# A change to a kernel

A Trainium2 kernel in Tile for eight cores. Each change is traced through the code before it is run; then its result is given, and at the end why.

## The inputs

From the reference program:

~~~python
D_MODEL = 2048
BATCH = 1
SEQ = 1024
DEPTH = 1
D_MIX = D_MODEL
POOL_WIDTH = D_MIX // 2
SSM_WIDTH = D_MIX - POOL_WIDTH
POOL_WINDOWS = (2, 4, 8, 16)
N_POOL_GROUPS = len(POOL_WINDOWS)
POOL_GROUP = POOL_WIDTH // N_POOL_GROUPS
SSM_GROUP = 16
N_SSM_GROUPS = SSM_WIDTH // SSM_GROUP
SSM_STATE = 64
PLE_DIM = 256
EPS = 1e-6
DT_MIN = 1e-3
DT_MAX = 1e-1
A_RE_MAX = -1e-4
kernel_name = "hybrid_pool_s5_parallel_heads"
_drawn_inputs = setup_float32
def setup_float32(seed: int = 0) -> dict:
    key = jax.random.key(0)
    ks = jax.random.split(key, 20)
    f32 = jnp.float32
    n = lambda k, shape, s: jax.random.normal(k, shape, f32) * s
    x = jax.random.normal(ks[0], (BATCH, SEQ, D_MODEL), f32)
    p = jax.random.normal(ks[1], (DEPTH, BATCH, SEQ, PLE_DIM), f32)
    norm_gain = 1.0 + n(ks[2], (DEPTH, D_MODEL), 0.02)
    w_in = n(ks[3], (DEPTH, D_MODEL, 2 * D_MIX), D_MODEL ** -0.5)
    w_pool = n(ks[4], (DEPTH, N_POOL_GROUPS, POOL_GROUP, POOL_GROUP), POOL_GROUP ** -0.5)
    pool_scale = 1.0 + n(ks[5], (DEPTH, POOL_WIDTH), 0.02)
    a_re = -0.5 + n(ks[6], (DEPTH, N_SSM_GROUPS, SSM_STATE), 0.01)
    a_im = (math.pi * jnp.arange(SSM_STATE, dtype=f32))[None, None, :] + n(
        ks[7], (DEPTH, N_SSM_GROUPS, SSM_STATE), 0.01)
    log_dt = jax.random.uniform(ks[8], (DEPTH, N_SSM_GROUPS), f32,
                                math.log(DT_MIN), math.log(DT_MAX))
    b_scale = (2.0 * SSM_GROUP) ** -0.5
    b_re = n(ks[9], (DEPTH, N_SSM_GROUPS, SSM_STATE, SSM_GROUP), b_scale)
    b_im = n(ks[10], (DEPTH, N_SSM_GROUPS, SSM_STATE, SSM_GROUP), b_scale)
    c_scale = SSM_STATE ** -0.5
    c_re = n(ks[11], (DEPTH, N_SSM_GROUPS, SSM_GROUP, SSM_STATE), c_scale)
    c_im = n(ks[12], (DEPTH, N_SSM_GROUPS, SSM_GROUP, SSM_STATE), c_scale)
    d_skip = n(ks[13], (DEPTH, SSM_WIDTH), 1.0)
    w_glu = n(ks[14], (DEPTH, SSM_WIDTH, 2 * SSM_WIDTH), SSM_WIDTH ** -0.5)
    w_out = n(ks[15], (DEPTH, D_MIX, D_MODEL), D_MIX ** -0.5)
    w_ple = n(ks[16], (DEPTH, PLE_DIM, D_MODEL), PLE_DIM ** -0.5)
    w_ple_gate = n(ks[17], (DEPTH, D_MODEL, D_MODEL), D_MODEL ** -0.5)
    final_gain = 1.0 + n(ks[18], (D_MODEL,), 0.02)
    return {"x": x, "p": p, "norm_gain": norm_gain, "w_in": w_in, "w_pool": w_pool,
            "pool_scale": pool_scale, "a_re": a_re, "a_im": a_im, "log_dt": log_dt,
            "b_re": b_re, "b_im": b_im, "c_re": c_re, "c_im": c_im, "d_skip": d_skip,
            "w_glu": w_glu, "w_out": w_out, "w_ple": w_ple, "w_ple_gate": w_ple_gate,
            "final_gain": final_gain}
def setup_float32(seed=0):
    import zlib
    import numpy as np
    out = dict(_drawn_inputs(seed))
    spreads = {}
    factors = {'norm_gain': 5.666,
     'pool_scale': 22.026,
     'a_re': 64.0,
     'a_im': 41.92,
     'log_dt': 42.184,
     'b_re': 58.896,
     'b_im': 58.88,
     'c_re': 59.28,
     'c_im': 58.264,
     'final_gain': 8.054,
     'p': 7.946,
     'w_ple': 7.938,
     'w_ple_gate': 8.0}
    for name, (base, spread) in spreads.items():
        noise = np.random.default_rng([zlib.crc32(name.encode()), seed]).standard_normal(out[name].shape)
        drawn = base * np.exp(spread * noise) if base else spread * noise
        out[name] = __import__('jax').numpy.asarray(drawn.astype(out[name].dtype))
    for name, factor in factors.items():
        out[name] = (out[name] * factor).astype(out[name].dtype)
    return out
def setup_inputs():
    return {k: jnp.asarray(v).astype(jnp.bfloat16) for k, v in setup_float32(0).items()}
~~~

## The kernel

This version passes the check below.

~~~python
import math
import numpy as np
from concourse import mybir, bass
from concourse.masks import make_identity
from concourse.libnrt import CoreAddress, get_dma_mask_from_physical, logical_to_physical_core_id
BF = mybir.dt.bfloat16
F32 = mybir.dt.float32
ACT = mybir.ActivationFunctionType
OP = mybir.AluOpType
RG = [list(range(8))]
ALL8 = ("core_a", "core_b", "hbm")
P = 128
MAGIC = 12582912.0
TWO_PI = 2.0 * math.pi
def input_shard_spec():
    return {
        "x": (None, ALL8, None),
        "p": (None, None, ALL8, None),
        "w_pool": (None, ("core_a", "core_b"), None, "hbm"),
        "pool_scale": (None, ALL8),
        "a_re": (None, ALL8, None),
        "a_im": (None, ALL8, None),
        "log_dt": (None, ALL8),
        "b_re": (None, ALL8, None, None),
        "b_im": (None, ALL8, None, None),
        "c_re": (None, ALL8, None, None),
        "c_im": (None, ALL8, None, None),
        "d_skip": (None, ALL8),
        "w_out": (None, None, ALL8),
        "w_ple": (None, None, ALL8),
        "w_ple_gate": (None, None, ALL8),
        "final_gain": (ALL8,),
    }
KEEP = {"w_ssm", "w_sg", "w_pg", "w_gl", "w_pe", "w_g", "w_p", "E1", "E2", "WV", "WS", "TB", "cosR", "sinR", "dec",
        "fg", "tab", "psc_raw", "ident", "mhalf", "F1", "Rk", "dk", "id16", "wpl", "p_sb", "us", "ut", "U", "zb", "zc", "xT0", "xT1", "sgs"}
def _core_table():
    t = np.zeros((8, 32), np.float32)
    for r in range(8):
        w = 2 << (r // 2)
        t[r, 0] = 1.0 / w
        for i in range(16):
            t[r, 1 + i] = w / min(i + 1, w)
    return t
def _split(v):
    c1 = np.float32(np.frombuffer(np.uint32(np.float32(v).view(np.uint32) & 0xFFFF0000).tobytes(), np.float32)[0])
    r = v - float(c1)
    c2 = np.float32(np.frombuffer(np.uint32(np.float32(r).view(np.uint32) & 0xFFFF0000).tobytes(), np.float32)[0])
    c3 = np.float32(r - float(c2))
    return float(c1), float(c2), float(c3)
def kernel(tc, ins, outs):
    nc = tc.nc
    out = outs[0]
    V, S, G, T, D = nc.vector, nc.scalar, nc.gpsimd, nc.tensor, nc.sync
    from contextlib import ExitStack
    with ExitStack() as es, ExitStack() as es2, ExitStack() as es3:
        pool = es.enter_context(tc.tile_pool(name="sb", bufs=1))
        ps = es.enter_context(tc.tile_pool(name="ps", bufs=1, space=bass.MemoryType.PSUM))
        cur = [pool]
        def sb(shape, dt, name, **kw):
            return (cur[0] if name not in KEEP else pool).tile(shape, dt, name=name, **kw)
        def acc(name):
            return ps.tile([P, 1024], F32, name=name, tag="acc", bufs=2)
        def sm(name, shape=None, dt=F32):
            return ps.tile(shape or [P, 512], dt, name=name, tag="sm", bufs=4)
        hn = [sb([P, 8, 512], BF, f"hn{q}") for q in range(4)]
        pT = sb([P, 2, 8, 128], BF, "pT")
        xc = sb([P, 8, 256], BF, "xc")
        gall = [sb([P, 8, 8, 128], BF, "gall")]
        yaall = [sb([P, 8, 512], BF, f"yaall{h}") for h in range(2)]
        yball = [sb([P, 8, 512], BF, f"yball{h}") for h in range(2)]
        u_ex = sb([P, 1024], BF, "u_ex")
        hall = hn
        fin = [yaall[0], yball[0], yaall[1], yball[1]]
        fsa = sb([P, 4, 9, 2], F32, "fsa")
        fsm = [fsa[:, q] for q in range(4)]
        shared = [*hn, pT, xc, *gall, *yaall, *yball, fsa, u_ex]
        early = ExitStack()
        cur[0] = early.enter_context(tc.tile_pool(name="early", bufs=1))
        es2.enter_context(tc.manual_schedule())
        V.memset(fsa[:], 1.0)
        V.memset(fsa[:, :, 8, :], 1e-6)
        SYNC = mybir.DependencyInfo(mybir.DependencyClass.Sync, mybir.DependencyReason.DATA)
        x_sb = sb([P, 2048], BF, "x_sb")
        for lo, hi in ((0, 1280), (1280, 2048)):
            D.dma_start(out=x_sb[:, lo:hi], in_=ins["x"][0, :, lo:hi])
        ident = sb([P, P], BF, "ident")
        make_identity(nc, ident[:])
        mhalf = sb([P, 1], F32, "mhalf")
        G.memset(mhalf[:], -0.5)
        cc = es3.enter_context(tc.collective(replica_groups=RG, shared_outs=[t[:] for t in shared], sems=25))
        sems = list(cc.sems)
        one = sb([P, 1], F32, "one")
        V.memset(one[:], 1.0)
        dummy = sb([P, 1], F32, "dummy")
        S.activation(dummy[:], one[:], ACT.Exp)
        pidS = D.partition_id()
        w_in = ins["w_in"]
        def wslice(pid, blk, n, lo=0, nk=16):
            return w_in[0, lo * P:(lo + nk) * P, bass.ds(pid * 128 + blk * 1024, n)].rearrange("(k p) c -> p k c", p=P)
        ldt = sb([P, 8], BF, "ldt")
        S.dma_start(out=ldt[:], in_=ins["log_dt"][0, :].partition_broadcast(P))
        a_raw = sb([8, 2, 2, 64], BF, "a_raw")
        for i, nm in enumerate(("a_re", "a_im")):
            S.dma_start(out=a_raw[:, i, :, :], in_=ins[nm][0, :, :].unsqueeze(1).to_broadcast([8, 2, 64]))
        gn_raw = sb([16, 128], BF, "gn_raw")
        S.dma_start(out=gn_raw[:], in_=ins["norm_gain"][0, :].rearrange("(k p) -> k p", p=P))
        w_ssm = sb([P, 16, 128], BF, "w_ssm", tag="wB")
        w_sg = sb([P, 16, 128], BF, "w_sg")
        def wload(w, blk, lo, n, after=None):
            ld = D.dma_start(out=w[:, lo:lo + n], in_=wslice(pidS, blk, 128, lo=lo, nk=n))
            if after is not None:
                tc.add_manual_dep(ld.ins, after.ins.name, SYNC)
        wload(w_ssm, 2, 0, 8)
        wload(w_sg, 3, 0, 8)
        c_raw = sb([P, 2, 2, 64], BF, "c_raw")
        b_raw = sb([P, 2, 8, 16], BF, "b_raw")
        for i, nm in enumerate(("c_re", "c_im")):
            D.dma_start(out=c_raw[:, i, :, :], in_=ins[nm][0, :, :, :].rearrange("g c n -> (g c) n").unsqueeze(1).to_broadcast([P, 2, 64]))
        for i, nm in enumerate(("b_re", "b_im")):
            for h in range(2):
                D.dma_start(out=b_raw[h * 64:(h + 1) * 64, i, :, :], in_=ins[nm][0, :, :, :].rearrange("g n c -> n g c"))
        dsk = sb([16, 8], BF, "dsk")
        D.dma_start(out=dsk[:], in_=ins["d_skip"][0, :].rearrange("(g c) -> c g", c=16))
        id16 = sb([16, 16], F32, "id16")
        TB = sb([P, 8, 128], BF, "TB")
        def bcast(dst, src, sem, pat="R p f -> S p R f", a2a=False, wait=True, **kw):
            k = {"rearrange": pat} if a2a else {"repeat": pat}
            return cc.remote_dma_broadcast_einops(dst, src, remote_sem=sem, **k, **kw)
        ss = sb([P, 5], F32, "ss")
        V.memset(ss[:, 4:5], 1e-6)
        junk = sb([P, 640], BF, "junk", tag="ta")
        junk2 = sb([P, 640], BF, "junk2", tag="tb")
        dt = sb([P, 8], F32, "dt")
        r2048 = 1.0 / math.sqrt(2048.0)
        for i, lo, n in ((0, 0, 640), (2, 1280, 384)):
            S.activation(junk[:, 0:n], x_sb[:, lo:lo + n], ACT.Square, scale=r2048, accum_out=ss[:, i:i + 1])
            half = x_sb[:, lo + n:lo + 2 * n]
            V.scalar_tensor_tensor(junk2[:, 0:n], half, 1.0 / 2048, half, OP.mult, OP.mult, accum_out=ss[:, i + 1:i + 2])
        S.activation(dt[:], ldt[:], ACT.Exp)
        aps = sm("aps", [P, 2, 8], BF)
        for i in range(2):
            T.transpose(aps[:, i, :], a_raw[:, i, :, :].rearrange("g h n -> g (h n)"), ident[:8, :8])
        a_s = acc("a_s")
        def warm(n):
            for _ in range(n):
                T.matmul(a_s[:, 0:512], lhsT=ident[:], rhs=x_sb[:, 0:512], start=True, stop=True)
        ms = sb([P, 1], F32, "ms")
        V.reduce_sum(ms[:], ss[:], axis=mybir.AxisListType.X)
        rstd = sb([P, 1], F32, "rstd")
        G.tensor_tensor(rstd[:], ms[:], mhalf[:], OP.pow)
        tau = sb([P, 4, 8, 9], F32, "tau")
        G.iota(tau[:], [[0, 4], [0, 8], [1, 9]], base=0, channel_multiplier=0, allow_small_or_imprecise_dtypes=True)
        kio = sb([P, 8, 128], F32, "kio", tag="tc")
        G.iota(kio[:], [[0, 8], [1, 128]], base=0, channel_multiplier=0, allow_small_or_imprecise_dtypes=True)
        lam_re = sb([P, 8], F32, "lam_re")
        lam_im = sb([P, 8], F32, "lam_im")
        V.tensor_scalar(lam_re[:], aps[:, 0, :], -1e-4, None, OP.min)
        V.tensor_copy(lam_im[:], aps[:, 1, :])
        Ad = sb([P, 8], F32, "Ad")
        ang = sb([P, 8], F32, "ang")
        V.tensor_mul(Ad[:], lam_re[:], dt[:])
        V.tensor_mul(ang[:], lam_im[:], dt[:])
        nrd = sb([P, 8], F32, "nrd")
        red = sb([P, 8], F32, "red")
        frac = sb([P, 8], F32, "frac")
        f8 = sb([P, 8], F32, "f8")
        n8 = sb([P, 8], F32, "n8")
        c1, c2, c3 = _split(TWO_PI)
        xn = sb([P, 2048], BF, "xn")
        gain = sb([P, 16], F32, "gain")
        gps = sm("gps", [P, 16], BF)
        T.transpose(gps[:], gn_raw[:], ident[:16, :16])
        xt = []
        ht = [sb([P, 512], BF, f"ht{q}") for q in range(4)]
        def trans(q):
            V.tensor_scalar(xn[:, q * 512:(q + 1) * 512], x_sb[:, q * 512:(q + 1) * 512], rstd[:, 0:1], None, OP.mult)
            if q == 0:
                V.tensor_copy(gain[:], gps[:])
            w = 2 if q == 0 else 4
            tp = [sm(f"xt{q}{c}", [P, w, 128], BF) for c in range(4 // w)]
            for i in range(4):
                kt = q * 4 + i
                T.transpose(tp[i // w][:, i % w, :], xn[:, kt * 128:(kt + 1) * 128], ident[:])
            xt.append(tp)
        def evac(q, lo=0, n=4):
            if q % 2 == 0:
                return V.tensor_mul(ht[q][:, lo * 128:(lo + n) * 128].rearrange("p (i t) -> p i t", i=n), xt[q][lo // n][:],
                                    gain[:, q * 4 + lo:q * 4 + lo + n].unsqueeze(2).to_broadcast([P, n, 128]))
            for i in range(4):
                r = S.activation(ht[q][:, i * 128:(i + 1) * 128], xt[q][0][:, i, :], ACT.Copy, scale=gain[:, q * 4 + i:q * 4 + i + 1])
            return r
        def send(q, sem=None, sl=slice(0, 512)):
            sem = sems[q] if sem is None else sem
            inc = bcast(hn[q][:, :, sl], ht[q][:, sl], sem)
            cc.wait_inc(sem, inc, acquire=[hn[q][:, :, sl]])
        warm(3)
        trans(0)
        trans(1)
        warm(2)
        evac(0, 0, 2)
        send(0, sems[21], slice(0, 256))
        ev0 = evac(0, 2, 2)
        send(0, sems[0], slice(256, 512))
        trans(2)
        trans(3)
        ev1 = evac(1)
        V.tensor_scalar(nrd[:], ang[:], 1.0 / TWO_PI, MAGIC, OP.mult, OP.add)
        V.tensor_scalar(nrd[:], nrd[:], MAGIC, None, OP.subtract)
        V.scalar_tensor_tensor(red[:], nrd[:], -c1, ang[:], OP.mult, OP.add)
        V.scalar_tensor_tensor(red[:], nrd[:], -c2, red[:], OP.mult, OP.add)
        V.scalar_tensor_tensor(red[:], nrd[:], -c3, red[:], OP.mult, OP.add)
        V.tensor_scalar(frac[:], red[:], 1.0 / TWO_PI, None, OP.mult)
        mg_in = sb([P, 8, 9], F32, "mg_in")
        V.tensor_mul(mg_in[:], tau[:, 0, :, :], Ad[:].unsqueeze(2).to_broadcast([P, 8, 9]))
        V.tensor_scalar(f8[:], frac[:], 8.0, None, OP.mult)
        V.tensor_scalar(n8[:], f8[:], MAGIC, MAGIC, OP.add, OP.subtract)
        V.tensor_sub(f8[:], f8[:], n8[:])
        mag = sb([P, 8, 9], F32, "mag")
        S.activation(mag[:], mg_in[:], ACT.Exp)
        S.activation(dummy[:], mag[:, 0, 0:1], ACT.Silu)
        send(1, sems[1], slice(0, 256))
        send(1, sems[23], slice(256, 512))
        ev2 = evac(2)
        send(2, sems[2], slice(0, 256))
        send(2, sems[24], slice(256, 512))
        ev3 = evac(3)
        G.tensor_mul(kio[:], kio[:], f8[:].unsqueeze(2).to_broadcast([P, 8, 128]))
        send(3, sems[3], slice(0, 256))
        send(3, sems[20], slice(256, 512))
        inc = bcast(xc[:], x_sb[:], sems[5], "R p (S c) -> S p R c", a2a=True)
        cc.wait_inc(sems[5], inc, acquire=[xc[:]])
        kr = sb([P, 8, 128], F32, "kr", tag="td")
        cps = sm("cps", [P, 2, 128], BF)
        for i in range(2):
            T.transpose(cps[:, i, :], c_raw[:, i].rearrange("p h n -> p (h n)"), ident[:])
        cT = sb([P, 2, 8, 16], F32, "cT")
        wload(w_ssm, 2, 8, 4, ev0)
        wload(w_sg, 3, 8, 4, ev1)
        wload(w_ssm, 2, 12, 4, ev2)
        wload(w_sg, 3, 12, 4, ev3)
        def proj(dst, w, q, tiles=range(4)):
            for h in range(2):
                for i in tiles:
                    kt = q * 4 + i
                    m = T.matmul(dst[:, h * 512:(h + 1) * 512], lhsT=w[:, kt, :],
                                 rhs=hn[q][:, 4 * h:4 * h + 4, i * 128:(i + 1) * 128],
                                 start=(kt == 0), stop=(kt == 15))
            return m
        a_g = acc("a_g")
        ph = sb([P, 4], F32, "ph")
        for i, (lo, hi) in enumerate(((0.25, 0.5), (0.5, 0.75), (0.25, 0.0), (0.5, 0.25))):
            V.memset(ph[0:64, i:i + 1], lo)
            V.memset(ph[64:128, i:i + 1], hi)
        th1 = sb([P, 2, 8], F32, "th1")
        th2 = sb([P, 2, 8], F32, "th2")
        V.tensor_scalar(th1[:, 0], frac[:], 0.25, None, OP.add)
        V.tensor_copy(th1[:, 1], frac[:])
        V.tensor_scalar(th2[:], th1[:], MAGIC, MAGIC, OP.add, OP.subtract)
        V.tensor_sub(th1[:], th1[:], th2[:])
        sc = sb([P, 2, 8], F32, "sc")
        S.activation(sc[:], th1[:], ACT.Sin, scale=6.283185)
        tt = sb([P, 4, 8, 9], F32, "tt")
        t2 = sb([P, 4, 8, 9], F32, "t2")
        V.tensor_mul(tt[:], tau[:], frac[:].unsqueeze(1).unsqueeze(3).to_broadcast([P, 4, 8, 9]))
        V.tensor_add(tt[:], tt[:], ph[:].unsqueeze(2).unsqueeze(3).to_broadcast([P, 4, 8, 9]))
        V.tensor_scalar(t2[:], tt[:], MAGIC, MAGIC, OP.add, OP.subtract)
        V.tensor_sub(tt[:], tt[:], t2[:])
        cs4 = sb([P, 4, 8, 9], F32, "cs4")
        S.activation(cs4[:], tt[:], ACT.Sin, scale=6.283185)
        nre = sb([P, 8], F32, "nre")
        nim = sb([P, 8], F32, "nim")
        den = sb([P, 8], F32, "den")
        tq = sb([P, 8], F32, "tq")
        tr = sb([P, 8], F32, "tr")
        qre = sb([P, 8], F32, "qre")
        qim = sb([P, 8], F32, "qim")
        V.tensor_mul(den[:], lam_re[:], lam_re[:])
        V.tensor_mul(tq[:], lam_im[:], lam_im[:])
        V.tensor_mul(nre[:], sc[:, 0], mag[:, :, 1])
        V.tensor_mul(nim[:], sc[:, 1], mag[:, :, 1])
        V.tensor_add(den[:], den[:], tq[:])
        V.tensor_scalar(nre[:], nre[:], 1.0, None, OP.subtract)
        V.reciprocal(den[:], den[:])
        V.tensor_mul(qre[:], nre[:], lam_re[:])
        V.tensor_mul(tq[:], nim[:], lam_im[:])
        V.tensor_mul(qim[:], nim[:], lam_re[:])
        V.tensor_mul(tr[:], nre[:], lam_im[:])
        V.tensor_add(qre[:], qre[:], tq[:])
        V.tensor_sub(qim[:], qim[:], tr[:])
        V.tensor_mul(qre[:], qre[:], den[:])
        V.tensor_mul(qim[:], qim[:], den[:])
        V.tensor_mul(cs4[:], cs4[:], mag[:].unsqueeze(1).to_broadcast([P, 4, 8, 9]))
        Y1 = sb([P, 8, 8], F32, "Y1")
        Y2 = sb([P, 8, 8], F32, "Y2")
        ty = sb([P, 8, 8], F32, "ty")
        tz = sb([P, 8, 8], F32, "tz")
        qreb = qre[:].unsqueeze(2).to_broadcast([P, 8, 8])
        qimb = qim[:].unsqueeze(2).to_broadcast([P, 8, 8])
        V.tensor_mul(Y1[:], cs4[:, 2, :, 0:8], qreb)
        V.tensor_mul(ty[:], cs4[:, 3, :, 0:8], qimb)
        V.tensor_mul(Y2[:], cs4[:, 3, :, 0:8], qreb)
        V.tensor_mul(tz[:], cs4[:, 2, :, 0:8], qimb)
        V.tensor_add(Y1[:], Y1[:], ty[:])
        V.tensor_sub(Y2[:], Y2[:], tz[:])
        F1 = sb([P, 8, 8, 16], BF, "F1")
        f1a = sb([P, 8, 8, 16], F32, "f1a", tag="ta")
        f1b = sb([P, 8, 8, 16], F32, "f1b", tag="tb")
        for j in range(8):
            V.tensor_mul(f1a[:, :, j, :], b_raw[:, 0], Y1[:, :, 7 - j:8 - j].to_broadcast([P, 8, 16]))
            (V if j < 3 else G).tensor_mul(f1b[:, :, j, :], b_raw[:, 1], Y2[:, :, 7 - j:8 - j].to_broadcast([P, 8, 16]))
        V.tensor_scalar(kr[:], kio[:], MAGIC, MAGIC, OP.add, OP.subtract)
        V.tensor_sub(kio[:], kio[:], kr[:])
        V.tensor_copy(cT[:].rearrange("p i g c -> p i (g c)"), cps[:])
        V.tensor_add(F1[:], f1a[:], f1b[:])
        S.activation(one[:], one[:], ACT.Copy)
        sinR = sb([P, 1024], BF, "sinR")
        cosR = sb([P, 1024], BF, "cosR")
        S.activation(sinR[:], kio[:].rearrange("p g k -> p (g k)"), ACT.Sin, scale=6.283185)
        hpi = sb([P, 1], F32, "hpi")
        V.memset(hpi[:], math.pi / 2)
        S.activation(kr[:], kio[:], ACT.Abs)
        S.activation(cosR[:], kr[:].rearrange("p g k -> p (g k)"), ACT.Sin, scale=-6.283185, bias=hpi[:])
        dec = sb([P, 8, 128], F32, "dec")
        V.tensor_copy(dec[:], mag[:, :, 8:9].to_broadcast([P, 8, 128]))
        V.memset(dec[:, :, 0:1], 0.0)
        warm(1)
        for q in range(3):
            for i in ((0, 1), (2, 3)):
                proj(a_s, w_ssm, q, i)
                m = proj(a_g, w_sg, q, i)
            if q == 1:
                w_p = sb([P, 16, 128], BF, "w_p")
                wload(w_p, 0, 0, 16, m)
                wpl = sb([P, 2, 128], BF, "wpl")
                odd = nc.s_assert_within(pidS & 1, 0, 1)
                for i in range(2):
                    D.dma_start(out=wpl[:, i, :], in_=ins["w_pool"][0, 0, bass.ds(odd * 128 if i == 0 else 128 - odd * 128, 128), :])
                w_pg = sb([P, 16, 128], BF, "w_pg")
                wload(w_pg, 1, 0, 16)
                p_sb = sb([P, 256], BF, "p_sb")
                D.dma_start(out=p_sb[:], in_=ins["p"][0, 0, :, :])
                psc_raw = sb([P, 1], BF, "psc_raw")
                D.dma_start(out=psc_raw[:], in_=ins["pool_scale"][0, :].rearrange("(p o) -> p o", o=1))
                fg = sb([P, 256], BF, "fg")
                D.dma_start(out=fg[:], in_=ins["final_gain"][:].partition_broadcast(P))
        proj(a_s, w_ssm, 3, (0, 1))
        proj(a_g, w_sg, 3, (0, 1))
        proj(a_s, w_ssm, 3, (2, 3))
        w_gl = sb([P, 8, 2, 128], BF, "w_gl", tag="wB")
        for i in range(2):
            D.dma_start(out=w_gl[:, :, i, :], in_=ins["w_glu"][0, :, bass.ds(pidS * 128 + i * 1024, 128)].rearrange("(k p) c -> p k c", p=P))
        w_pe = sb([P, 2, 256], BF, "w_pe")
        D.dma_start(out=w_pe[:], in_=ins["w_ple"][0, :, :].rearrange("(k p) c -> p k c", p=P))
        us = sb([P, 1024], BF, "us", tag="zb")
        S.copy(us[:, 0:512], a_s[:, 0:512])
        S.copy(us[:, 512:1024], a_s[:, 512:1024])
        WV = sb([P, 8, 128], BF, "WV")
        WS = sb([P, 8, 128], BF, "WS")
        wvp = sm("wvp", [P, 8, 128], BF)
        for g in range(8):
            T.transpose(wvp[:, g, :], F1[:, g].rearrange("p j c -> p (j c)"), ident[:])
        S.activation(WV[:], wvp[:], ACT.Copy)
        S.activation(WS[:, :, 0:64], wvp[:, :, 64:128], ACT.Copy)
        S.activation(WS[:, :, 64:128], wvp[:, :, 0:64], ACT.Copy, scale=-1.0)
        proj(a_g, w_sg, 3, (2, 3))
        tk = sm("tk", [P, 8, 128], BF)
        ut = sb([P, 8, 8, 16], BF, "ut", tag="zc")
        for j in range(8):
            T.transpose(tk[:, j, :], us[:, bass.ds(j, 128, 8)], ident[:])
        E1 = sb([P, 8, 9, 16], BF, "E1")
        E2 = sb([P, 8, 9, 16], BF, "E2")
        e1 = sb([P, 8, 9, 16], F32, "e1", tag="ta")
        e2 = sb([P, 8, 9, 16], F32, "e2", tag="tb")
        cre = cT[:, 0].unsqueeze(2).to_broadcast([P, 8, 9, 16])
        cim = cT[:, 1].unsqueeze(2).to_broadcast([P, 8, 9, 16])
        X1 = cs4[:, 0].unsqueeze(3).to_broadcast([P, 8, 9, 16])
        X2 = cs4[:, 1].unsqueeze(3).to_broadcast([P, 8, 9, 16])
        V.tensor_mul(e1[:], cre, X1)
        G.tensor_mul(e2[:], cim, X2)
        e3 = sb([P, 8, 9, 16], F32, "e3", tag="te")
        e4 = sb([P, 8, 9, 16], F32, "e4", tag="tf")
        G.tensor_mul(e4[:], cim, X1)
        V.tensor_add(E1[:], e1[:], e2[:])
        V.tensor_copy(ut[:].rearrange("p g j c -> p j g c"), tk[:].rearrange("p j (g c) -> p j g c", g=8))
        xT = [sb([P, 1024], BF, f"xT{ct}") for ct in range(2)]
        def x_trans(ct):
            xp = sm("xp", [P, 8, 128], BF)
            for R in range(8):
                T.transpose(xp[:, R, :], xc[:, R, ct * 128:(ct + 1) * 128], ident[:])
            S.copy(xT[ct][:].rearrange("p (j k) -> p k j", j=8), xp[:].rearrange("p r (k j) -> p (r k) j", j=8))
        x_trans(0)
        V.tensor_mul(e3[:], cre, X2)
        make_identity(nc, id16[:])
        dkf = sb([16, 8], F32, "dkf")
        dk = sb([16, 8, 16], F32, "dk")
        G.tensor_copy(dkf[:], dsk[:])
        G.tensor_mul(dk[:], id16[:].unsqueeze(1).to_broadcast([16, 8, 16]), dkf[:].unsqueeze(2).to_broadcast([16, 8, 16]))
        up = sm("up", [P, 8, 128], BF)
        for g in range(8):
            T.transpose(up[:, g, :], ut[:, g].rearrange("p j c -> p (j c)"), ident[:])
        U = sb([P, 8, 128], BF, "U")
        V.tensor_copy(U[:], up[:])
        Rk = sb([16, 8, 128], BF, "Rk")
        for hf in range(2):
            kp = sm("kp", [16, 4, 128])
            for g4 in range(4):
                g = hf * 4 + g4
                T.matmul(kp[:, g4, :], lhsT=F1[:, g, 7, :], rhs=E1[:, g, 0:8, :].rearrange("p t c -> p (t c)"), start=True, stop=True)
            gs = slice(hf * 4, hf * 4 + 4)
            V.tensor_add(Rk[:, gs, 0:16], kp[:, :, 0:16], dk[:, gs, :])
            S.copy(Rk[:, gs, 16:128], kp[:, :, 16:128])
        sgs = sb([P, 1024], BF, "sgs")
        for h in range(2):
            S.activation(sgs[:].rearrange("p (j k) -> p k j", j=8)[:, 64 * h:64 * h + 64, :],
                         a_g[:, h * 512:(h + 1) * 512].rearrange("p (k j) -> p k j", j=8), ACT.Silu)
        a_p = acc("a_p")
        proj(a_p, w_p, 0)
        V.tensor_sub(E2[:], e3[:], e4[:])
        G.memset(TB[:], 0.0)
        pidG = G.partition_id()
        tab_d = nc.inline_tensor(_core_table(), name="core_tab")
        tab = sb([P, 32], F32, "tab")
        G.dma_start(out=tab[:], in_=tab_d[bass.ds(pidG, 1), :].squeeze(0).partition_broadcast(P))
        early.close()
        cur[0] = es2.enter_context(tc.tile_pool(name="late", bufs=1, reuse_waits="tile"))
        zb = sb([P, 1024], BF, "zb", tag="zb")
        zc = sb([P, 8, 128], BF, "zc", tag="zc")
        zs = sb([P, 8, 128], BF, "zs")
        m1 = sb([P, 1024], F32, "m1", tag="m1")
        m2 = sb([P, 1040], F32, "m2", tag="m2")
        for h in range(2):
            vp = sm("vp")
            vs = sm("vs")
            for g4 in range(4):
                g = h * 4 + g4
                T.matmul(vp[:, g4 * 128:(g4 + 1) * 128], lhsT=WV[:, g, :], rhs=U[:, g, :], start=True, stop=True)
                T.matmul(vs[:, g4 * 128:(g4 + 1) * 128], lhsT=WS[:, g, :], rhs=U[:, g, :], start=True, stop=True)
            sl = slice(h * 512, (h + 1) * 512)
            V.tensor_mul(m1[:, sl], vp[:], cosR[:, sl])
            V.tensor_mul(m2[:, sl], vs[:], sinR[:, sl])
            V.tensor_add(m1[:, sl], m1[:, sl], m2[:, sl])
            V.tensor_tensor_scan(zb[:, sl], dec[:, 4 * h:4 * h + 4, :].rearrange("p g k -> p (g k)"), m1[:, sl], 0.0, OP.mult, OP.add)
            V.tensor_mul(zc[:, 4 * h:4 * h + 4].rearrange("p g k -> p (g k)"), zb[:, sl], cosR[:, sl])
            (G if h == 0 else V).tensor_mul(zs[:, 4 * h:4 * h + 4].rearrange("p g k -> p (g k)"), zb[:, sl], sinR[:, sl])
        proj(a_p, w_p, 1)
        x_trans(1)
        cs = sb([P, 16 + 1024], F32, "cs", tag="m2")
        ones = sb([P, 1024], BF, "ones")
        G.memset(ones[:], 1.0)
        G.memset(cs[:, 0:16], 0.0)
        proj(a_p, w_p, 2)
        proj(a_p, w_p, 3)
        u_me = sb([P, 1024], BF, "u_me")
        for h in range(2):
            S.copy(u_me[:, h * 512:(h + 1) * 512], a_p[:, h * 512:(h + 1) * 512])
        for arm in tc.SwitchCoreId([mybir.EngineType.Pool], n=128):
            rank = arm.logical % 8
            me = logical_to_physical_core_id(arm.logical, 0)
            mate = logical_to_physical_core_id(arm.logical - rank + (rank ^ 1), 0)
            to = CoreAddress.from_physical(mate)
            cc.remote_dma(u_ex[:], u_me[:], remote_sem=sems[22], pid=to.pnc, routing_id=to.rid, dma_engine_mask=get_dma_mask_from_physical(me, mate))
            cc.wait_inc(sems[22], bin(get_dma_mask_from_physical(mate, me)).count("1"), acquire=[u_ex[:]])
        pp = sm("pp", [P, 2, 128], BF)
        for i in range(2):
            T.transpose(pp[:, i, :], p_sb[:, i * 128:(i + 1) * 128], ident[:])
        pt_s = sb([P, 256], BF, "pt_s")
        S.copy(pt_s[:], pp[:].rearrange("p a b -> p (a b)"))
        inc = bcast(pT[:], pt_s[:].rearrange("p (a t) -> p a t", a=2), sems[4], "R p a t -> S p a R t")
        cc.wait_inc(sems[4], inc, acquire=[pT[:]])
        a_q = acc("a_q")
        proj(a_q, w_pg, 0)
        proj(a_q, w_pg, 1)
        w_g = sb([P, 16, 256], BF, "w_g", tag="wA")
        D.dma_start(out=w_g[:], in_=ins["w_ple_gate"][0, :, :].rearrange("(k p) c -> p k c", p=P))
        for j in range(8):
            D.dma_start(out=TB[j * 16:(j + 1) * 16, :, j * 16:128], in_=Rk[:, :, 0:(8 - j) * 16])
        w_o = sb([P, 16, 256], BF, "w_o", tag="wC")
        D.dma_start(out=w_o[:], in_=ins["w_out"][0, :, :].rearrange("(k p) c -> p k c", p=P))
        tot = []
        def ssm_out(h):
            yp = sm("yp")
            for g4 in range(4):
                g = h * 4 + g4
                b0 = g4 * 128
                T.matmul(yp[:, b0:b0 + 128], lhsT=TB[:, g, :], rhs=U[:, g, :], start=True, stop=False)
                T.matmul(yp[:, b0 + 1:b0 + 128], lhsT=E1[:, g, 1:9, :].rearrange("p t c -> p (t c)"), rhs=zc[:, g, 0:127], start=False, stop=False)
                T.matmul(yp[:, b0 + 1:b0 + 128], lhsT=E2[:, g, 1:9, :].rearrange("p t c -> p (t c)"), rhs=zs[:, g, 0:127], start=False, stop=True)
            for g4 in range(4):
                g = h * 4 + g4
                gl = sb([P, 128], BF, f"gl{g}")
                S.activation(gl[:], yp[:, g4 * 128:g4 * 128 + 128], ACT.Gelu_apprx_tanh)
                tot.append(bcast(gall[0][g * 16:(g + 1) * 16], gl[:].rearrange_multi_partition("(j c) k -> j c k", c=16), sems[6], "R j c k -> S c j R k"))
        ssm_out(0)
        ssm_out(1)
        cc.wait_inc(sems[6], sum(tot), acquire=[t[:] for t in gall])
        a_m = acc("a_m")
        for c, u in enumerate((u_me, u_ex)):
            for h in range(2):
                T.matmul(a_m[:, h * 512:(h + 1) * 512], lhsT=wpl[:, c, :], rhs=u[:, h * 512:(h + 1) * 512], start=(c == 0), stop=(c == 1))
        psc = sb([P, 1], F32, "psc")
        V.tensor_copy(psc[:], psc_raw[:])
        V.tensor_tensor_scan(cs[:, 16:], ones[:], a_m[:], 0.0, OP.mult, OP.add)
        pidV = V.partition_id()
        win = sb([P, 1024], F32, "win", tag="m1")
        V.tensor_sub(win[:], cs[:, 16:], cs[:, bass.ds(nc.s_assert_within(16 - (1 << ((pidV >> 1) + 1)), 0, 14), 1024)])
        V.tensor_mul(win[:, 0:16], win[:, 0:16], tab[:, 1:17])
        V.scalar_tensor_tensor(win[:], win[:], tab[:, 0:1], a_m[:], OP.mult, OP.subtract)
        proj(a_q, w_pg, 2)
        proj(a_q, w_pg, 3)
        pgs = sb([P, 1024], BF, "pgs")
        for h in range(2):
            S.activation(pgs[:, h * 512:(h + 1) * 512], a_q[:, h * 512:(h + 1) * 512], ACT.Silu)
        ya = sb([P, 1024], BF, "ya")
        V.scalar_tensor_tensor(ya[:].rearrange("p (j k) -> p k j", j=8), win[:].rearrange("p (k j) -> p k j", j=8), psc[:, 0:1],
                               pgs[:].rearrange("p (k j) -> p k j", j=8), OP.mult, OP.mult)
        inc = sum(bcast(yaall[h][:], ya[:, h * 512:(h + 1) * 512], sems[7]) for h in range(2))
        cc.wait_inc(sems[7], inc, acquire=[t[:] for t in yaall])
        ple = sb([P, 8, 256], BF, "ple")
        for b in range(0, 8, 2):
            pp_ = sm("plep", [P, 2, 256])
            for i in range(2):
                for k2 in range(2):
                    T.matmul(pp_[:, i, :], lhsT=pT[:, k2].rearrange("p r t -> p (r t)")[:, bass.ds(b + i, 128, 8)], rhs=w_pe[:, k2, :], start=(k2 == 0), stop=(k2 == 1))
            S.activation(ple[:, b:b + 2, :], pp_[:], ACT.Copy, scale=0.5)
        th = sb([P, 1024], F32, "th", tag="m1")
        tg = sb([P, 1040], F32, "tg", tag="m2")
        for h in range(2):
            ag = acc(f"ag{h}")
            for ct in (1, 0):
                for R in range(8):
                    T.matmul(ag[:, ct * 512:ct * 512 + 512], lhsT=w_gl[:, R, ct, :], rhs=gall[0][:, 4 * h:4 * h + 4, R, :],
                             start=(R == 0), stop=(R == 7))
            sl = slice(h * 512, (h + 1) * 512)
            S.activation(th[:, sl], ag[:, 512:1024], ACT.Tanh, scale=0.5)
            V.scalar_tensor_tensor(tg[:, sl], th[:, sl], 1.0, ag[:, 0:512], OP.add, OP.mult)
            yb = sb([P, 512], BF, f"yb{h}")
            V.scalar_tensor_tensor(yb[:], tg[:, sl], 0.5, sgs[:, sl], OP.mult, OP.mult)
            inc = bcast(yball[h][:], yb[:], sems[8 + h])
            cc.wait_inc(sems[8 + h], inc, acquire=[yball[h][:]])
        hnat = sb([P, 8, 256], BF, "hnat")
        hTs = [sb([P, 2, 512], BF, f"hT{h}") for h in range(2)]
        def natural(h, hT):
            hp = sm("hp", [P, 4, 256], BF)
            for b in range(4):
                for ct in range(2):
                    T.transpose(hp[:, b, ct * 128:(ct + 1) * 128], hT[:, ct, b * 128:(b + 1) * 128], ident[:])
            V.tensor_copy(hnat[:, 4 * h:4 * h + 4, :], hp[:])
        for h in range(2):
            hT = hTs[h]
            for ct in range(2):
                o_ = sm(f"ao{h}{ct}")[:]
                for R in range(8):
                    T.matmul(o_, lhsT=w_o[:, R, ct * 128:(ct + 1) * 128], rhs=yaall[h][:, R, :], start=(R == 0), stop=False)
                if h == 1 and ct == 0:
                    natural(0, hTs[0])
                for R in range(8):
                    T.matmul(o_, lhsT=w_o[:, 8 + R, ct * 128:(ct + 1) * 128], rhs=yball[h][:, R, :], start=False, stop=(R == 7))
                V.tensor_add(hT[:, ct, :], o_, xT[ct][:, h * 512:(h + 1) * 512])
            inc = sum(bcast(hall[2 * h + ct][:], hT[:, ct, :], sems[10 + h]) for ct in range(2))
            cc.wait_inc(sems[10 + h], inc, acquire=[hall[2 * h + ct][:] for ct in range(2)])
        pieces = [(b, 1) for b in range(8)]
        def gate(p):
            b0, n = pieces[p]
            fs = sb([P, n, 256], BF, f"fs{p}")
            sqs = sb([P, n], F32, f"sqs{p}")
            gp = sm("gp", [P, 2, 256])
            for i in range(n):
                b = b0 + i
                for R in range(8):
                    for ct in range(2):
                        T.matmul(gp[:, i, :], lhsT=hall[2 * (b // 4) + ct][:, R, (b % 4) * 128:(b % 4 + 1) * 128], rhs=w_g[:, R * 2 + ct, :],
                                 start=(R == 0 and ct == 0), stop=(R == 7 and ct == 1))
            if p == 7:
                v = fin[2][:, 0:1, 256:512]
                G.tensor_scalar(v, v, sts[5][:, 0:1], None, OP.mult)
            t_ = cur[0].tile([P, 1, 256], F32, name="t_", bufs=4)
            S.activation(t_[:, 0:n], gp[:, 0:n], ACT.Tanh, scale=0.5)
            if p == 7:
                finish(5, True)
            V.scalar_tensor_tensor(t_[:, 0:n], t_[:, 0:n], 1.0, ple[:, b0:b0 + n, :], OP.add, OP.mult)
            V.tensor_add(t_[:, 0:n], t_[:, 0:n], hnat[:, b0:b0 + n, :])
            (V if p >= 4 else G).tensor_mul(fs[:], t_[:, 0:n], fg[:].unsqueeze(1).to_broadcast([P, n, 256]))
            j_ = cur[0].tile([P, 256], BF, name="j_", bufs=2)
            for i in range(n):
                S.activation(j_[:], t_[:, i], ACT.Square, scale=r2048, accum_out=sqs[:, i:i + 1])
            q, o = b0 // 2, b0 % 2
            if p == 7:
                finish(5, True, slice(5, 6))
            for arm in tc.SwitchCoreId([mybir.EngineType.Pool], n=128):
                rank = arm.logical % 8
                root = logical_to_physical_core_id(arm.logical - rank, 0)
                to = CoreAddress.from_physical(root)
                masks = [get_dma_mask_from_physical(logical_to_physical_core_id(arm.logical - rank + r, 0), root) for r in range(8)]
                for dst, src in ((fin[q][:, rank, o * 256:(o + n) * 256], fs[:].rearrange("p a b -> p (a b)")), (fsm[q][:, rank, o:o + n], sqs[:])):
                    cc.remote_dma(dst, src, remote_sem=sems[12 + p], pid=to.pnc, routing_id=to.rid, dma_engine_mask=masks[rank])
                if rank == 0:
                    cc.wait_inc(sems[12 + p], 2 * sum(bin(m).count("1") for m in masks),
                                acquire=[fin[q][:, :, o * 256:(o + n) * 256], fsm[q][:, 0:8, o:o + n]])
        sts = {}
        def stats(p):
            b0, n = pieces[p]
            q, o = b0 // 2, b0 % 2
            sts[p] = st = sb([P, n], F32, f"st{p}")
            for i in range(n):
                V.reduce_sum(st[:, i:i + 1], fsm[q][:, :, o + i], axis=mybir.AxisListType.X)
            G.tensor_tensor(st[:], st[:], mhalf[:].to_broadcast([P, n]), OP.pow)
        def finish(p, act, part=None):
            q, o = p // 2, p % 2
            n = 2 if p >= 5 else 0
            v = fin[q][:, :, o * 256:(o + 1) * 256]
            if act:
                r = part or slice(8 - n, 8)
                S.activation(v[:, r], v[:, r], ACT.Copy, scale=sts[p][:, 0:1])
            else:
                for r in ((slice(0, 4), slice(4, 6)) if p == 7 else (slice(1, 5),) if p == 5 else (slice(0, 8 - n),)):
                    V.tensor_scalar(v[:, r], v[:, r], sts[p][:, 0:1], None, OP.mult)
        for p in range(8):
            gate(p)
            if p == 0:
                natural(1, hTs[1])
            if p >= 1:
                stats(p - 1)
            if p >= 2:
                finish(p - 2, False)
        for p in (6, 7):
            if p == 7:
                stats(7)
            finish(p, True)
            finish(p, False)
        for arm in tc.SwitchCoreId([mybir.EngineType.SP], n=128):
            if arm.logical % 8 == 0:
                for b in range(8):
                    for r in (slice(0, 4), slice(4, 8)) if b == 7 else (slice(0, 8),):
                        D.dma_start(out=out[0, bass.ds(b, 128, 8), :].rearrange("k (r c) -> k r c", r=8)[:, r], in_=fin[b // 2][:, r, (b % 2) * 256:(b % 2 + 1) * 256])
~~~

## The check

Each version is built for the chip and then run in the instruction-level simulator with its race detector on. The run must end, and the outputs must be finite and agree with the reference within bounds. A version can fail by a data race, a semaphore race, a deadlock, NaN or inf, wrong values, a read of memory that it has not written, or a refusal by the build. The simulator fills memory that was never written with NaN and refuses most reads of bytes that still belong to an earlier tile. Tile gives a tile its slot at its first write; tiles of one tag take their slots in the order in which the code first writes them, while other ready work may be reordered; a deadlock over slots is found when the kernel is built. The race detector takes semaphore waits and drains, with what follows from them, as order. Queue order serves between TensorE's matmuls and transposes, except in the row-tile case below; on another engine it does not order a compute instruction's write after an earlier compute instruction's read, whatever the distance. It also counts as data races, when nothing orders them, two engines on one PSUM bank and 32-partition quadrant, reads included; two matmuls from different row tiles of one tiling mode into one bank and quadrant; and two Pool instructions in which different Q7 cores both read or both write the same 16 partitions, the cores being counted from each operand's start partition. A wait on an engine's compute instruction covers its earlier compute instructions. Most reads of SBUF or PSUM bytes last written under another tensor's name are refused, padding included.

## Change 1, to the kernel above

~~~diff
--- before.py
+++ after.py
@@ -55,6 +55,7 @@
     with ExitStack() as es, ExitStack() as es2, ExitStack() as es3:
         pool = es.enter_context(tc.tile_pool(name="sb", bufs=1))
         ps = es.enter_context(tc.tile_pool(name="ps", bufs=1, space=bass.MemoryType.PSUM))
+        dpool = es.enter_context(tc.tile_pool(name="dr", bufs=1, space=bass.MemoryType.DRAM))
         cur = [pool]
         def sb(shape, dt, name, **kw):
             return (cur[0] if name not in KEEP else pool).tile(shape, dt, name=name, **kw)
@@ -330,30 +331,37 @@
                 m = proj(a_g, w_sg, q, i)
             if q == 1:
                 w_p = sb([P, 16, 128], BF, "w_p")
-                wload(w_p, 0, 0, 16, m)
+                for c in range(0, 16, 4):
+                    wload(w_p, 0, c, 4, m)
                 wpl = sb([P, 2, 128], BF, "wpl")
                 odd = nc.s_assert_within(pidS & 1, 0, 1)
                 for i in range(2):
                     D.dma_start(out=wpl[:, i, :], in_=ins["w_pool"][0, 0, bass.ds(odd * 128 if i == 0 else 128 - odd * 128, 128), :])
-                w_pg = sb([P, 16, 128], BF, "w_pg")
-                wload(w_pg, 1, 0, 16)
-                p_sb = sb([P, 256], BF, "p_sb")
-                D.dma_start(out=p_sb[:], in_=ins["p"][0, 0, :, :])
-                psc_raw = sb([P, 1], BF, "psc_raw")
-                D.dma_start(out=psc_raw[:], in_=ins["pool_scale"][0, :].rearrange("(p o) -> p o", o=1))
-                fg = sb([P, 256], BF, "fg")
-                D.dma_start(out=fg[:], in_=ins["final_gain"][:].partition_broadcast(P))
         proj(a_s, w_ssm, 3, (0, 1))
         proj(a_g, w_sg, 3, (0, 1))
         proj(a_s, w_ssm, 3, (2, 3))
+        us = sb([P, 1024], BF, "us", tag="zb")
+        for h in range(2):
+            S.copy(us[:].rearrange("p (j k) -> p k j", j=8)[:, 64 * h:64 * h + 64, :],
+                   a_s[:, h * 512:(h + 1) * 512].rearrange("p (k j) -> p k j", j=8))
+        U = sb([P, 8, 128], BF, "U")
+        ud = dpool.tile([P, 8, 128], BF, name="ud")
+        D.dma_start(out=ud[:].rearrange("p j k -> p (j k)"), in_=us[:])
+        for j in range(8):
+            D.dma_start(out=U[j * 16:(j + 1) * 16, :, :], in_=ud[:, j, :].rearrange("(g c) k -> c g k", c=16))
+        w_pg = sb([P, 16, 128], BF, "w_pg")
+        wload(w_pg, 1, 0, 16)
+        p_sb = sb([P, 256], BF, "p_sb")
+        D.dma_start(out=p_sb[:], in_=ins["p"][0, 0, :, :])
+        psc_raw = sb([P, 1], BF, "psc_raw")
+        D.dma_start(out=psc_raw[:], in_=ins["pool_scale"][0, :].rearrange("(p o) -> p o", o=1))
+        fg = sb([P, 256], BF, "fg")
+        D.dma_start(out=fg[:], in_=ins["final_gain"][:].partition_broadcast(P))
         w_gl = sb([P, 8, 2, 128], BF, "w_gl", tag="wB")
         for i in range(2):
             D.dma_start(out=w_gl[:, :, i, :], in_=ins["w_glu"][0, :, bass.ds(pidS * 128 + i * 1024, 128)].rearrange("(k p) c -> p k c", p=P))
         w_pe = sb([P, 2, 256], BF, "w_pe")
         D.dma_start(out=w_pe[:], in_=ins["w_ple"][0, :, :].rearrange("(k p) c -> p k c", p=P))
-        us = sb([P, 1024], BF, "us", tag="zb")
-        S.copy(us[:, 0:512], a_s[:, 0:512])
-        S.copy(us[:, 512:1024], a_s[:, 512:1024])
         WV = sb([P, 8, 128], BF, "WV")
         WS = sb([P, 8, 128], BF, "WS")
         wvp = sm("wvp", [P, 8, 128], BF)
@@ -363,10 +371,6 @@
         S.activation(WS[:, :, 0:64], wvp[:, :, 64:128], ACT.Copy)
         S.activation(WS[:, :, 64:128], wvp[:, :, 0:64], ACT.Copy, scale=-1.0)
         proj(a_g, w_sg, 3, (2, 3))
-        tk = sm("tk", [P, 8, 128], BF)
-        ut = sb([P, 8, 8, 16], BF, "ut", tag="zc")
-        for j in range(8):
-            T.transpose(tk[:, j, :], us[:, bass.ds(j, 128, 8)], ident[:])
         E1 = sb([P, 8, 9, 16], BF, "E1")
         E2 = sb([P, 8, 9, 16], BF, "E2")
         e1 = sb([P, 8, 9, 16], F32, "e1", tag="ta")
@@ -381,7 +385,6 @@
         e4 = sb([P, 8, 9, 16], F32, "e4", tag="tf")
         G.tensor_mul(e4[:], cim, X1)
         V.tensor_add(E1[:], e1[:], e2[:])
-        V.tensor_copy(ut[:].rearrange("p g j c -> p j g c"), tk[:].rearrange("p j (g c) -> p j g c", g=8))
         xT = [sb([P, 1024], BF, f"xT{ct}") for ct in range(2)]
         def x_trans(ct):
             xp = sm("xp", [P, 8, 128], BF)
@@ -395,11 +398,6 @@
         dk = sb([16, 8, 16], F32, "dk")
         G.tensor_copy(dkf[:], dsk[:])
         G.tensor_mul(dk[:], id16[:].unsqueeze(1).to_broadcast([16, 8, 16]), dkf[:].unsqueeze(2).to_broadcast([16, 8, 16]))
-        up = sm("up", [P, 8, 128], BF)
-        for g in range(8):
-            T.transpose(up[:, g, :], ut[:, g].rearrange("p j c -> p (j c)"), ident[:])
-        U = sb([P, 8, 128], BF, "U")
-        V.tensor_copy(U[:], up[:])
         Rk = sb([16, 8, 128], BF, "Rk")
         for hf in range(2):
             kp = sm("kp", [16, 4, 128])
@@ -428,6 +426,13 @@
         zs = sb([P, 8, 128], BF, "zs")
         m1 = sb([P, 1024], F32, "m1", tag="m1")
         m2 = sb([P, 1040], F32, "m2", tag="m2")
+        proj(a_p, w_p, 1)
+        x_trans(1)
+        cs = sb([P, 16 + 1024], F32, "cs", tag="m2")
+        ones = sb([P, 1024], BF, "ones")
+        G.memset(ones[:], 1.0)
+        G.memset(cs[:, 0:16], 0.0)
+        proj(a_p, w_p, 2)
         for h in range(2):
             vp = sm("vp")
             vs = sm("vs")
@@ -442,13 +447,6 @@
             V.tensor_tensor_scan(zb[:, sl], dec[:, 4 * h:4 * h + 4, :].rearrange("p g k -> p (g k)"), m1[:, sl], 0.0, OP.mult, OP.add)
             V.tensor_mul(zc[:, 4 * h:4 * h + 4].rearrange("p g k -> p (g k)"), zb[:, sl], cosR[:, sl])
             (G if h == 0 else V).tensor_mul(zs[:, 4 * h:4 * h + 4].rearrange("p g k -> p (g k)"), zb[:, sl], sinR[:, sl])
-        proj(a_p, w_p, 1)
-        x_trans(1)
-        cs = sb([P, 16 + 1024], F32, "cs", tag="m2")
-        ones = sb([P, 1024], BF, "ones")
-        G.memset(ones[:], 1.0)
-        G.memset(cs[:, 0:16], 0.0)
-        proj(a_p, w_p, 2)
         proj(a_p, w_p, 3)
         u_me = sb([P, 1024], BF, "u_me")
         for h in range(2):
~~~

### Trace

1. The diff in order.
 - Pool hunk: adds `dpool`, a DRAM pool with bufs=1.
 - `w_p` hunk: one 16-tile load becomes four `wload(w_p, 0, c, 4, m)`. The loads of `w_pg`, `p_sb`, `psc_raw`, `fg` leave the `q == 1` block.
 - After projection 3: `us` (tag `zb`, pool `sb`) is now written in a j-major order by two `S.copy`. `ud` in DRAM is written from `us`, and `U` is read back by eight DMAs. The moved loads follow on `D`.
 - Removed: the old `us` copies, `tk`, `ut` (tag `zc`), `up`, the transposes and the `U` copy.
 - Late part: `proj(a_p, w_p, 1)`, `x_trans(1)`, `cs` (tag `m2`), `ones`, two `G.memset`s and `proj(a_p, w_p, 2)` move above the `for h in range(2)` scan loop.

2. `w_p` chunks. c = 0, 4, 8, 12 with n = 4: `w[:, lo:lo + n]` covers 0:4, 4:8, 8:12, 12:16, and `wslice` takes rows c·128 to (c+4)·128 of `w_in`. All 16 tiles are written once. The dependency on `m`, the last `proj(a_g, w_sg, 1, ...)` matmul, waits on nothing that needs `w_p`. Closed.

3. Layout of `us`. Is the new `U` the old one? Old: `us[p, t]`, `tk[k, j, p] = us[p, j + 8k]`, then `ut[k, g, j, c]`, then `U[j*16+c, g, k] = u[g*16+c, 8k+j]`. New: the destination view "p (j k) -> p k j" gives `us[p, j*128+k]`, and the source view "p (k j) -> p k j" gives t = 8k+j inside a half. For h = 0, k runs 0..63, so t runs 0..511. For h = 1, k runs 64..127 and `a_s[:, 512:1024]` gives t = 512 + 8(k-64) + j = 8k+j. Then `ud[p, j, k]` holds that value, and `ud[:, j, :]` as "(g c) k -> c g k" lands at `U[j*16+c, g, k]`. For j = 0, partitions 0..15; j = 3, 48..63; j = 7, 112..127. The result is equal to the old one and every partition is written.

4. Legality of those accesses. `S.copy` reads PSUM fp32 and writes SBUF bf16, a legal ScalarE direction. The destination step of 256 bytes affects speed only. The `D` DMAs move bf16 to bf16 without a cast. The SBUF side of each `U` DMA takes partitions from dim 0 (c), with g and k as steps along the row, as the Trainium skill's DMA page requires; the g/c shuffle lies on the DRAM side.

5. Order through DRAM. Could a `U` read pass the write of `ud`? Two DMAs on one queue are not ordered by the queue, as the Trainium skill's DMA page says. `ud` is a pool tile, so its write and the eight reads are tracked accesses, and Tile emits the semaphore waits. The bytes are written under the name `ud` before they are read. Closed.

6. The `D` queue. Can `ud[...] <- us` block a load which `us` itself needs? `us` needs `proj(a_s, w_ssm, 3, ...)`, hence `w_ssm` chunks and `hn[3]`. The `w_ssm` loads come earlier on `D`, and `hn[3]` comes by broadcasts issued earlier in the code. The loads behind it serve later work: `w_pg` for `a_q`, `w_gl` for the gated part, `p_sb` for `pp`. No cycle here. In tag `zb`, `us` is first written before `zb`, and the last reader of `us` is now the `ud` DMA, which comes before the scan. Closed.

7. PSUM tags. `tk` and `up` drop out of `sm`, each with both writers and readers. The remaining order is `wvp`, `xp`, `kp`, `kp`, `xp`, `vp`, `vs`, and each is evacuated before its slot is needed again. For `acc`, `a_p` follows `a_s`, whose readers are the two `us` copies; `a_p` then stays through `proj(a_p, w_p, 3)` and `u_me`. Moving projections 1 and 2 up changes no slot: the group starts at kt = 0 and stops at kt = 15 in its own two banks.

8. Tag `m2` in the late pool, with bufs=1. Three tiles share one slot: `m2 = sb([P, 1040], F32, "m2", tag="m2")`, `cs = sb([P, 16 + 1024], F32, "cs", tag="m2")`, and later `tg`. `m2` and `cs` are each 4160 bytes per partition. The slot goes to a tile at its first write, not at `tile()`. Before the change the first write of `m2` is `V.tensor_mul(m2[:, sl], vs[:], sinR[:, sl])` at h = 0, and its last read is `V.tensor_add(m1[:, sl], m1[:, sl], m2[:, sl])` at h = 1; only after both does `G.memset(cs[:, 0:16], 0.0)` appear. After the change that memset stands above the loop. So `cs` is first written first and takes the slot, although `m2` was declared first.

9. When is `cs` released? Its later accesses are `V.tensor_tensor_scan(cs[:, 16:], ones[:], a_m[:], ...)` and `V.tensor_sub(win[:], cs[:, 16:], cs[:, ...])`. Both are printed after the loop, after `ssm_out(0)` and `ssm_out(1)`. The first write of `m2` at h = 0 must wait for that `tensor_sub` to finish, as there is no second slot.

10. Could VectorE work be reordered so that `cs` finishes first? The schedule is `tc.manual_schedule()`, so the `m2` multiply precedes the scan into `cs` on `V`. Even with reordering, test the data. `win` is `tag="m1"` in the same bufs=1 pool. Tile `m1` has its first write in `V.tensor_mul(m1[:, sl], vp[:], cosR[:, sl])`, printed before `win`, so `win` must wait until `m1` is released. The last reads of `m1` are the h = 1 `tensor_tensor_scan` into `zb`, which follows `V.tensor_add(m1, m1, m2)`. Hence: `m2` waits for `cs` to be released; `cs` waits for `tensor_sub` into `win`; `win` waits for `m1`; `m1` waits for the add that reads `m2`. The cycle closes on slots alone and no order of ready work breaks it.

11. Could `m2` and `cs` differ in pool? Neither name is in `KEEP`, and `cur[0]` is the `late` pool at both calls, with `bufs=1` and no `bufs` override. Both are one tag. `reuse_waits="tile"` names how waits for reuse are made; it adds no second slot. The finding stands.

12. The rest of the moved block. `ones` has its own slot and its memset needs nothing new. `x_trans(1)` reads `xc`, already acquired, and writes `xT[1]`, a kept tile. `zc` now stands alone in its tag. None of these adds another fault.

13. Weighing. The `us`/`ud`/`U` route carries the same values with tracked order. The moved `G.memset(cs[:, 0:16], 0.0)` gives `cs` the only `m2` slot ahead of `m2`, while the release of `cs` needs work behind `m2`. This is certain on every schedule and would be met while the build places slots, before any simulated value exists. The forecast is a deadlock over slots found at build.

Verdict before the run: it deadlocks (chance of passing: 3 in 100).

### Result

The version deadlocked.

~~~text
concourse.bass_interp.DeadlockException: Deadlock detected!
Tile m2_570 (needed by I-612, InstTensorTensor from kernel.py::445) is waiting for a slot of tag 'm2' (without tag= or offset=, a tile's tag is its name) of pool 'late' (bufs=1); all of that tag's slots are held by cs_589.
If the tiles on a line above must be live at the same time, raise bufs= for their tag or give some of them another tag.
Core 0, ins I-613, InstTensorTensor from kernel.py::446 deadlocked waiting for instruction I-612, InstTensorTensor from kernel.py::445 to complete in instruction I-613
Core 0, ins I-614, InstTensorScalarPtr from kernel.py::447 deadlocked waiting for instruction I-613, InstTensorTensor from kernel.py::446 to complete in instruction I-614
Core 0, ins I-615, InstTensorTensor from kernel.py::448 deadlocked waiting for instruction I-614, InstTensorScalarPtr from kernel.py::447 to complete in instruction I-615
Core 0, ins I-616, InstTensorTensor from kernel.py::449 deadlocked waiting for instruction I-614, InstTensorScalarPtr from kernel.py::447 to complete in instruction I-616
Core 0, ins I-627, InstTensorTensor from kernel.py::444 deadlocked waiting for instruction I-615, InstTensorTensor from kernel.py::448 to start in instruction I-627
Core 0, ins I-628, InstTensorTensor from kernel.py::445 deadlocked waiting for instruction I-627, InstTensorTensor from kernel.py::444 to start in instruction I-628
Core 0, ins I-629, InstTensorTensor from kernel.py::446 deadlocked waiting for instruction I-627, InstTensorTensor from kernel.py::444 to complete in instruction I-629
Core 0, ins I-629, InstTensorTensor from kernel.py::446 deadlocked waiting for instruction I-628, InstTensorTensor from kernel.py::445 to complete in instruction I-629
Core 0, ins I-630, InstTensorScalarPtr from kernel.py::447 deadlocked waiting for instruction I-629, InstTensorTensor from kernel.py::446 to complete in instruction I-630
Core 0, ins I-631, InstTensorTensor from kernels/tile_o
~~~

## Trying a fix

Steps 8 to 10 found this fault: I-612 (line 445) is the h = 0 multiply whose first write needs `m2_570`, and `cs_589` holds the only slot. I-613 to I-631 queue behind it. The message is cut in I-631. The memset of `cs` belongs after the loop.

~~~diff
--- before.py
+++ after.py
@@ -429,8 +429,6 @@
         proj(a_p, w_p, 1)
         x_trans(1)
-        cs = sb([P, 16 + 1024], F32, "cs", tag="m2")
         ones = sb([P, 1024], BF, "ones")
         G.memset(ones[:], 1.0)
-        G.memset(cs[:, 0:16], 0.0)
         proj(a_p, w_p, 2)
         for h in range(2):
@@ -448,4 +446,6 @@
             V.tensor_mul(zc[:, 4 * h:4 * h + 4].rearrange("p g k -> p (g k)"), zb[:, sl], cosR[:, sl])
             (G if h == 0 else V).tensor_mul(zs[:, 4 * h:4 * h + 4].rearrange("p g k -> p (g k)"), zb[:, sl], sinR[:, sl])
+        cs = sb([P, 16 + 1024], F32, "cs", tag="m2")
+        G.memset(cs[:, 0:16], 0.0)
         proj(a_p, w_p, 3)
         u_me = sb([P, 1024], BF, "u_me")
~~~

`m2` is now written first in its tag, and the h = 1 add releases it without needing `cs`; `cs` and later `tg` follow in turn. No slot or byte is added. The remaining risk is a fault that the deadlock hid, chiefly in the `us`, `ud`, `U` route through DRAM or the moved loads. Its index mapping matches the old one and its accesses are tracked, so a pass is likely. Chance of passing: 86 in 100.

The patched version passed the check.

The pass confirms that the deadlock goes with the early memset and that no fault that the check finds stood behind it; the patched version was not run on a chip. It cures the fault and gives up only the early zeroing of `cs`. A tag of its own for `cs` would be another place only if 4160 more bytes per partition fit, which was not counted. "I-613 to I-631 queue behind it" says too much: the message lists I-613 to I-616 and I-627 to I-631.

## Why change 1 failed

A tile takes its slot at its first write, and tiles of one tag are first written in code order; this rule is Tile's. In the passing kernel `G.memset(cs[:, 0:16], 0.0)` stood after the scan loop, behind the last read of `m2` in `V.tensor_add(m1[:, sl], m1[:, sl], m2[:, sl])`, so the one slot was free by then.

On a chip. The build stops while the instructions are being ordered, so no program exists and nothing reaches a chip.

The trace in hindsight. The forecast was right, and steps 8 to 10 decided it.

Step 7 is false in "The remaining order is `wvp`, `xp`, `kp`, `kp`, `xp`, `vp`, `vs`": the loop runs twice, so `vp` and `vs` come twice, `aps`, `gps`, the `xt` tiles and `cps` come before `wvp`, and `pp`, `yp` and the later tiles of the tag come after. The slip does not touch the verdict.

The patched version keeps the `us`, `ud`, `U` route, the four `w_p` loads and the early projections. Its pass bears out steps 2 to 6 in the simulator.

To carry over. When a change moves a tile's first write earlier, list the other tiles of its tag and pool: with `bufs=1`, a write moved ahead of a sibling's first write makes that sibling wait for the moved tile's last use, so check that nothing up to that use waits for the sibling, be it by data, by another slot or by the order of an engine's queue. With more slots the sibling waits once all of them are taken, until one of their holders is released, so check that at least one can be released without it.
